# A change to a kernel

A Trainium2 kernel in Tile. Each change is traced through the code before it is run; then its result is given, and at the end why.

## The inputs

From the reference program:

~~~python
D_MODEL = 1024
BATCH = 1
SEQ = 512
DEPTH = 2
HEAD_DIM = 64
ATTN_SCALE = HEAD_DIM ** -0.5
ROPE_THETA = 10000.0
Q_BLOCK = 128
NEG_INF = -1e30
NORM_EPS = 1e-6
A_HEADS = D_MODEL // (4 * HEAD_DIM)
A_KV_HEADS = max(1, A_HEADS // 2)
A_WINDOW = 128
B_HEADS = D_MODEL // (4 * HEAD_DIM)
B_KV_HEADS = 1
CMP_STRIDE = 16
CMP_LEN = 2 * CMP_STRIDE
CMP_HIDDEN = 4 * HEAD_DIM
SLC_LEN = 64
SLC_TOPK = 16
NSA_WINDOW = 512
SLC_FORCED_SCORE = 1e9
C_HEAD_DIM = 128
C_HEADS = D_MODEL // (2 * C_HEAD_DIM)
CONV_WIDTH = 4
GDN_CHUNK = 64
D_FF_RAW = -(-8 * D_MODEL // 3)
D_FF = -(-D_FF_RAW // 256) * 256
A_Q = A_HEADS * HEAD_DIM
A_KV = A_KV_HEADS * HEAD_DIM
B_Q = B_HEADS * HEAD_DIM
B_KV = B_KV_HEADS * HEAD_DIM
B_GATES = 3 * B_HEADS
C_QK = C_HEADS * C_HEAD_DIM
MIX_WIDTH = A_Q + B_Q + C_QK
IN_SPLITS = (A_Q, A_KV, A_KV, B_Q, B_KV, B_KV, B_KV, B_KV, B_KV, B_KV, B_GATES, 3 * C_QK, C_QK, C_HEADS, C_HEADS)
IN_WIDTH = sum(IN_SPLITS)
_drawn_inputs = setup_inputs
def setup_inputs(seed: int = 0) -> dict:
    key = jax.random.key(seed)
    ks = jax.random.split(key, 24)
    f32 = jnp.float32
    L, D = DEPTH, D_MODEL
    cmp_in = CMP_LEN * HEAD_DIM
    def nrm(k, shape, scale):
        return jax.random.normal(k, shape, f32) * scale
    dt = jnp.exp(jax.random.uniform(ks[16], (L, C_HEADS), f32, math.log(1e-3), math.log(1e-1)))
    return {
        'x': nrm(ks[0], (BATCH, SEQ, D), 1.0),
        'c': nrm(ks[1], (BATCH, D), 1.0),
        'norm_mix': 1.0 + nrm(ks[2], (L, D), 0.1),
        'norm_ffn': 1.0 + nrm(ks[3], (L, D), 0.1),
        'ada_w': nrm(ks[4], (L, D, 6 * D), 0.5 * D ** -0.5),
        'ada_b': nrm(ks[5], (L, 6 * D), 0.01),
        'w_in': nrm(ks[6], (L, D, IN_WIDTH), D ** -0.5),
        'attn_sinks': nrm(ks[7], (L, A_HEADS), 1.0),
        'cmp_k_w1': nrm(ks[8], (L, cmp_in, CMP_HIDDEN), cmp_in ** -0.5),
        'cmp_k_w2': nrm(ks[9], (L, CMP_HIDDEN, HEAD_DIM), CMP_HIDDEN ** -0.5),
        'cmp_v_w1': nrm(ks[10], (L, cmp_in, CMP_HIDDEN), cmp_in ** -0.5),
        'cmp_v_w2': nrm(ks[11], (L, CMP_HIDDEN, HEAD_DIM), CMP_HIDDEN ** -0.5),
        'cmp_pe_k': nrm(ks[12], (L, CMP_LEN, HEAD_DIM), 0.1),
        'cmp_pe_v': nrm(ks[13], (L, CMP_LEN, HEAD_DIM), 0.1),
        'gdn_conv_w': nrm(ks[14], (L, CONV_WIDTH, 3 * C_QK), CONV_WIDTH ** -0.5),
        'gdn_A_log': jnp.log(jax.random.uniform(ks[15], (L, C_HEADS), f32, 1.0, 16.0)),
        'gdn_dt_bias': dt + jnp.log(-jnp.expm1(-dt)),
        'gdn_norm': 1.0 + nrm(ks[17], (L, C_HEAD_DIM), 0.1),
        'w_out': nrm(ks[18], (L, MIX_WIDTH, D), MIX_WIDTH ** -0.5),
        'w_gate_up': nrm(ks[19], (L, D, 2 * D_FF), D ** -0.5),
        'w_down': nrm(ks[20], (L, D_FF, D), D_FF ** -0.5),
        'final_norm': 1.0 + nrm(ks[21], (D,), 0.1),
    }
def setup_inputs(seed=0):
    import zlib
    import numpy as np
    out = dict(_drawn_inputs(seed))
    spreads = {}
    factors = {'ada_b': 3.952,
     'attn_sinks': 33.305,
     'cmp_k_w1': 5.295,
     'cmp_k_w2': 5.023,
     'cmp_pe_k': 8.0,
     'cmp_pe_v': 8.0,
     'gdn_A_log': 3.808,
     'gdn_norm': 3.222}
    for name, (base, spread) in spreads.items():
        noise = np.random.default_rng([zlib.crc32(name.encode()), seed]).standard_normal(out[name].shape)
        drawn = base * np.exp(spread * noise) if base else spread * noise
        out[name] = jnp.asarray(drawn.astype(out[name].dtype))
    for name, factor in factors.items():
        out[name] = (out[name] * factor).astype(out[name].dtype)
    return out
~~~

## The kernel

This version passes the check below. Parts that the changes do not touch are left out, as marked.

~~~python
from contextlib import ExitStack
import numpy as np
import concourse.bass as bass
import concourse.tile as tile
from concourse import mybir
F32 = mybir.dt.float32
F32R = mybir.dt.float32r
AF = mybir.ActivationFunctionType
OP = mybir.AluOpType
AX = mybir.AxisListType
PSUM = bass.MemoryType.PSUM
D = 1024
S = 512
DEPTH = 2
NK = 8
NB = 4
NH = 4
HD = 64
CD = 128
D_FF = 2816
NF = D_FF // 128
NCMP = 31
CMPW = 32
EPS = 1e-6
NEG = -1e30
SCALE = HD ** -0.5
AQ, AK, AV, BQ, BKC, BKS, BVS, BKW, BVW, CQKV, CZ, CAB = (
    0, 256, 384, 512, 768, 896, 960, 1024, 1088, 1164, 2700, 3212)
_CONST = {}
def _consts():
# ... lines 31 to 61 left out
    at, cols = {}, 0
    for name, a in parts.items():
        at[name] = (cols, a.shape[1])
        cols += a.shape[1]
    return np.ascontiguousarray(np.concatenate(list(parts.values()), axis=1)), at
CONSTS, CONST_AT = _consts()
def trunk(ctx, tc, I, out, dbg=None):
    nc = tc.nc
    V, A, G, T = nc.vector, nc.scalar, nc.gpsimd, nc.tensor
    dbg = dbg or {}
    cp = ctx.enter_context(tc.tile_pool(name="cp", bufs=1))
    xp = ctx.enter_context(tc.tile_pool(name="xp", bufs=1))
    b8 = ctx.enter_context(tc.tile_pool(name="b8", bufs=1))
    wr = ctx.enter_context(tc.tile_pool(name="wr", bufs=2))
    wp = ctx.enter_context(tc.tile_pool(name="wp", bufs=2))
    c8 = ctx.enter_context(tc.tile_pool(name="c8", bufs=1))
    ab = ctx.enter_context(tc.tile_pool(name="ab", bufs=3))
    s2 = ctx.enter_context(tc.tile_pool(name="s2", bufs=16))
    sm = ctx.enter_context(tc.tile_pool(name="sm", bufs=1))
    ps = ctx.enter_context(tc.tile_pool(name="ps", bufs=3, space=PSUM))
    BANKS = dict(mm=2, gd=2, tp=2, po=2)
    def P(tag, name):
        return ps.tile([128, 512], F32, tag=tag, name=name, bufs=BANKS[tag])
    SLOTS = dict(u=6, g=4, vn=1, ot=1, st=1, pt=2)
    SLOT_OF = dict(ssq="st", vn="vn", ot="ot", st="st", ptt="pt", ee="pt")
    for n in ("gsq", "dt", "td", "pq", "p64", "osq", "kd"):
        SLOT_OF[n] = "g"
    def S2(name, dt=F32):
        tag = SLOT_OF.get(name, "u")
        return s2.tile([128, 512], dt, tag=tag, name=name, bufs=SLOTS[tag])
    def B8(tag, name, shape=(128, 4, 512), dt=F32):
        n = int(np.prod(shape[1:]))
        t = b8.tile([128, 2048], dt, tag=tag, name=name)
        t = t[:, :n]
        if len(shape) == 3:
            t = t.rearrange("p (a b) -> p a b", a=shape[1])
        return t
    def small(name, n, bufs=2):
        return sm.tile([128, n], F32, tag=name, name=name, bufs=bufs)
    def mm(o, l, r, start=True, stop=True):
        return T.matmul(o, l, r, start=start, stop=stop)
    def view4(t):
        return t.rearrange("p (a b) -> p a b", a=4)
    cst = cp.tile([128, CONST_AT["eye16"][0]], F32, name="cst")
    def const(name):
        a, n = CONST_AT[name]
        return cst[:, a:a + n]
    ident = const("ident")
    nv = 113 + 8
    vrow = [S2(f"vrow{l}") for l in range(DEPTH)]
    vcol = [cp.tile([128, nv], F32, name=f"vcol{l}") for l in range(DEPTH)]
    mods = [cp.tile([128, 48], F32, name=f"mods{l}") for l in range(DEPTH)]
    na = [cp.tile([128, 8], F32, name=f"na{i}") for i in range(2 * DEPTH)]
    hsc = cp.tile([128, DEPTH, 12], F32, name="hsc")
    mhalf = cp.tile([128, 16], F32, name="mhalf")
    onesd = cp.tile([128, 2], F32, name="onesd")
    scol = cp.tile([128, 8], F32, name="scol")
    cst_ = [cp.tile([128, 128], F32, name=f"cs{j}") for j in range(2)]
    xws = [cp.tile([128, 2, 4, 32], F32, name=f"xw{j}") for j in range(2)]
    kc = cp.tile([128, 64], F32, name="kc")
    vcb = cp.tile([128, 2, 128], F32, name="vcb")
    for t in cst_ + xws + [kc, vcb]:
        G.memset(t, 0.0)
    def rows(ap, n):
        return ap.rearrange("(r c) -> r c", c=128)[:n]
    nc.sync.dma_start(cst[:, 0:128], I["consts"][:, 0:128])
    nc.sync.dma_start(vrow[0][113:121, :128], rows(I["c"][0], 8))
    def load_vrows(l):
        v = vrow[l]
        nc.sync.dma_start(v[0:8, :128], rows(I["norm_mix"][l], 8))
        nc.sync.dma_start(v[8:16, :128], rows(I["norm_ffn"][l], 8))
        nc.sync.dma_start(v[16:64, :128], rows(I["ada_b"][l], 48))
        nc.sync.dma_start(v[64:112, :128], I["gdn_conv_w"][l].rearrange("w (r c) -> (w r) c", c=128))
        nc.sync.dma_start(v[112:113, :128], rows(I["gdn_norm"][l], 1))
    load_vrows(0)
    xin = [B8(f"q{2 + j}", f"xin{j}", (128, 2, 1024)) for j in range(2)]
    for j in range(2):
        nc.sync.dma_start(xin[j], I["x"][0, 256 * j:256 * j + 256].rearrange("(b p) c -> p b c", p=128))
    V.memset(mhalf, -0.5)
    V.memset(onesd, 1.0 / D)
    def turn_vrows(l, n):
        p = P("tp", "pv")
        T.transpose(p[:, :n], vrow[l][0:n, :128], ident[0:n, 0:n])
        V.tensor_copy(vcol[l][:, :n], p[:, :n])
    turn_vrows(0, 121)
    A.activation(scol, vcol[0][:, 113:121], AF.Silu)
    def ada_raw():
        return wr.tile([128, 4, 512], F32, tag="wraw", name="araw")
    def ada_raw2():
        return ab.tile([128, 2, 512], F32, tag="ab", name="araw2")
    def ada(l, m, halves=(0, 1), tile_=ada_raw, eng=G):
        for half in halves:
            c0 = m * D + half * 512
            c = m * 8 + half * 4
            k = 0
            acc = None
            while k < NK:
                raw = tile_()
                nk = raw.shape[1]
                nc.sync.dma_start(raw, I["ada_w"][l, k * 128:(k + nk) * 128, c0:c0 + 512]
                                  .rearrange("(k p) c -> p k c", p=128))
                for kk in range(nk):
                    t = raw[:, kk]
                    if tile_ is ada_raw:
                        if k == 0:
                            acc = S2("acc")
                        o = acc
                    else:
                        o = t
                    if eng is V and k:
                        V.scalar_tensor_tensor(o, t, scol[:, k:k + 1], acc, op0=OP.mult, op1=OP.add)
                    elif eng is V:
                        V.tensor_scalar(o, t, scol[:, 0:1], None, op0=OP.mult)
                    elif k:
                        A.activation(t, t, AF.Copy, scale=scol[:, k:k + 1])
                        G.tensor_tensor(o, t, acc, op=OP.add)
                    else:
                        A.activation(o, t, AF.Copy, scale=scol[:, 0:1])
                    acc = o
                    k += 1
                yield
            p = P("tp", "pada")
            for j in range(4):
                T.transpose(p[:, j * 128:j * 128 + 128], acc[:, j * 128:j * 128 + 128], ident)
            V.tensor_reduce(mods[l][:, c:c + 4], view4(p), axis=AX.X, op=OP.add)
            V.tensor_add(mods[l][:, c:c + 4], mods[l][:, c:c + 4], vcol[l][:, 16 + c:20 + c])
            if m in (1, 4):
                i = 2 * l + (m == 4)
                g = (0 if m == 1 else 8) + half * 4
                V.scalar_tensor_tensor(na[i][:, half * 4:half * 4 + 4], mods[l][:, c:c + 4], 1.0, vcol[l][:, g:g + 4],
                                       op0=OP.add, op1=OP.mult)
    def run(g):
        for _ in g:
            pass
    HALF = (slice(0, 256), slice(256, 512))
    class Norm:
        def __init__(self, a, b, tags):
            self.a, self.b, self.tags = a, b, tags
            self.pre, self.ssq = None, S2("ssq")
        def add(self, k, sl=slice(0, 512), eng=V):
            if k == 0:
                A.activation(self.ssq[:, sl], xt[k][:, sl], AF.Square)
                return
            sq = S2("sq")
            A.activation(sq[:, sl], xt[k][:, sl], AF.Square)
            eng.tensor_tensor(self.ssq[:, sl], self.ssq[:, sl], sq[:, sl], op=OP.add)
        def stat(self, i):
            p = P("tp", "pstat")
            for b in range(2):
                mm(p[:, b:b + 1], self.ssq[:, i * 256 + b * 128:i * 256 + b * 128 + 128], onesd[:, 0:1])
            ms = small("ms", 2)
            V.tensor_scalar(ms, p[:, 0:2], EPS, None, op0=OP.add)
            rs = small("rs", 2)
            G.tensor_tensor(rs, ms, mhalf[:, 0:2], op=OP.pow)
            pb = P("po", "pbc")[:, 0:256]
            for b in range(2):
                mm(pb[:, b * 128:b * 128 + 128], rs[:, b:b + 1].to_broadcast([128, 128]), ident)
            return pb
# ... lines 220 to 236 left out
        def parts(self):
            return tuple([self.h[2 * (k // 4) + n][:, k % 4] for k in range(NK)] for n in (0, 1))
    MIX, FFN = ("h0", "h1", "q2", "q3"), ("h0", "h1", "h2", "h3")
    class Last:
        def add(self, k, sl, eng):
            pass
    def norm_mix(l):
        return Norm(na[2 * l], mods[l][:, 0:8], MIX)
    def norm_ffn(l):
        return Norm(na[2 * l + 1], mods[l][:, 24:32], FFN)
    xt = [xp.tile([128, 512], F32, name=f"x{k}") for k in range(NK)]
# ... lines 248 to 252 left out
    first = iter([(b8, t) for t in ("h0", "h1", "q0", "q1")] + [(c8, t) for t in ("ck", "cq", "cv", "cz")])
    def first_raw():
        pool, tag = next(first)
        return pool.tile([128, 4, 512], F32, tag=tag, name="araw")
    def vt_weights(l):
# ... lines 258 to 260 left out
        for k0, nk in ((0, 3), (3, 3), (6, 2)):
            raw = ab.tile([128, 1024], F32, tag="ab", name="rawt")[:, :nk * 276].rearrange("p (k c) -> p k c", k=nk)
# ... lines 263 to 285 left out
    def raw_piece(w, r0, nk, c0, n):
        raw = wr.tile([128, 2048], F32, tag="wraw", name="wraw")
        v = raw[:, :nk * n].rearrange("p (k c) -> p k c", k=nk)
        nc.sync.dma_start(v, w[r0:r0 + 128 * nk, c0:c0 + n].rearrange("(k p) c -> p k c", p=128))
        return v
    def split(src, to=None):
        nk, n = src.shape[1], src.shape[2]
        if to is not None:
            hi, lo = to
        else:
            hi, lo = (wp.tile([128, 1024], F32R, tag=t, name=t)[:, :nk * n].rearrange("p (k c) -> p k c", k=nk)
                      for t in ("whi", "wlo"))
        A.activation(hi, src, AF.Copy)
        V.tensor_tensor(lo, src, hi.bitcast(F32), op=OP.subtract)
        return hi, lo
    def product(p, w, r, c0=0, sl=slice(0, 512)):
        (wh, wl), (rh, rl) = w, r
        n = len(rh)
        for k in range(n):
            a, b = wh[:, k, c0:c0 + 128], wl[:, k, c0:c0 + 128]
            mm(p[:, sl], a, rh[k][:, sl], start=(k == 0), stop=False)
            mm(p[:, sl], a, rl[k][:, sl], start=False, stop=False)
            mm(p[:, sl], b, rh[k][:, sl], start=False, stop=(k == n - 1))
    def update(m, p, g, norm_, sl=slice(0, 512)):
        V.scalar_tensor_tensor(xt[m][:, sl], p[:, sl], g, xt[m][:, sl], op0=OP.mult, op1=OP.add)
        if norm_ is not None:
            norm_.add(m, sl, G if m < NK - 1 else V)
    def late():
        nc.sync.dma_start(cst[:, 128:], I["consts"][:, 128:CONST_AT["eye16"][0]])
        for l in range(DEPTH):
            for n, name in enumerate(("attn_sinks", "gdn_A_log", "gdn_dt_bias")):
                src = I[name]
                nc.sync.dma_start(hsc[:, l, 4 * n:4 * n + 4], bass.AP(
                    tensor=src.tensor, offset=src.offset + 4 * l, ap=[[0, 128], [1, 4]]))
        load_vrows(1)
        turn_vrows(1, 113)
    def halves(ms, tile_, then, n):
        for m in ms:
            tile_(0, m)
        after = then(0)
        for j, m in enumerate(ms):
            tile_(1, m)
            for _ in range(n if j else 1):
                next(after, None)
        run(after)
        run(then(1))
    def resident(i, k, n):
        t = c8.tile([128, 2, k, n], F32R, tag=("ck", "cq", "cv", "cz")[i], name="wres")
        return t[:, 0], t[:, 1]
    def layer(l, side, norm, vt):
        w_in = I["w_in"][l]
        vc, md = vcol[l], mods[l]
        def feed(n=2):
            for _ in range(n):
                next(side, None)
# ... lines 341 to 345 left out
        vtok = c8.tile([128, NB, 256], F32, tag="vtok", name="vtok")
# ... lines 347 to 364 left out
        A.activation(e, e, AF.Exp, scale=-1.0)
        z = small("spz", 16, 1)
        V.tensor_scalar(z, e, 2.0, None, op0=OP.add)
# ... lines 368 to 375 left out
        V.scalar_tensor_tensor(q, q, 1.0, z, op0=OP.add, op1=OP.mult)
        V.tensor_scalar(xa, xa, 0.0, None, op0=OP.max)
        V.scalar_tensor_tensor(xa, q, 2.0, xa, op0=OP.mult, op1=OP.add)
# ... lines 379 to 387 left out
        A.activation(eg, p[:, 0:48], AF.Exp)
        nca = small("nca", 16, 1)
        V.tensor_scalar(nca, p[:, 48:64], -1.0, None, op0=OP.mult)
        egc, esuf, eglast = eg[:, 0:16], eg[:, 16:32], eg[:, 32:48]
        ckv = {n: c8.tile([128, NH, S], F32, tag=n, name=n) for n in ("ck", "cq", "cv", "cz")}
        def conv(p, n, hd):
            ti = {"cq": 0, "ck": 4, "cv": 8}[n] + hd
            cw = [vc[:, 64 + 12 * w + ti:65 + 12 * w + ti] for w in range(4)]
            acc = S2("cacc")
            A.activation(acc, p, AF.Identity, scale=cw[3])
            for s in (1, 2, 3):
                V.scalar_tensor_tensor(acc[:, s:], p[:, :S - s], cw[3 - s], acc[:, s:], op0=OP.mult, op1=OP.add)
            if n != "cv":
                A.activation(ckv[n][:, hd], acc, AF.Silu)
                return
            A.activation(acc, acc, AF.Silu)
            p = P("gd", "pt")
            for c in range(NB):
                T.transpose(p[:, c * 128:c * 128 + 128], acc[:, c * 128:c * 128 + 128], ident)
            V.tensor_tensor(ckv[n][:, :, hd * 128:hd * 128 + 128], view4(p),
                            beta[:, :, hd:hd + 1].to_broadcast([128, 4, 128]), op=OP.mult)
        def pair(c0, then, first=None):
            raw = raw_piece(w_in, 0, NK, c0, 256) if first is None else first
            for j in range(2):
                w = split(raw[:, :, j * 128:j * 128 + 128])
                p = P("mm" if first is None else "gd", "pj")
                for sl in (slice(0, 512),) if first is None else HALF:
                    product(p, w, h, 0, sl)
                then(p, j)
                feed()
        def convs(n, off):
            for j in range(2):
                pair(CQKV + off + 256 * j, lambda p, i: conv(p, n, 2 * j + i), ck_raw if (n, j) == ("ck", 0) else None)
        convs("ck", 512)
        convs("cq", 0)
        ck, cq, cv, cz = ckv["ck"], ckv["cq"], ckv["cv"], ckv["cz"]
        ss = small("ss", 32, 1)
        def turn(src, c):
            p = P("gd", "pt")
            for hd in range(NH):
                T.transpose(p[:, hd * 128:hd * 128 + 128], src[:, hd, c * 128:c * 128 + 128], ident)
            return p
        def sumsq(p, dst, junk):
            A.activation(junk, p, AF.Square)
            V.tensor_reduce(dst, view4(junk), axis=AX.X, op=OP.add)
        for c in range(NB):
            p = turn(ck, c)
            j = S2("gsq")
            sumsq(p, ss[:, 4 * c:4 * c + 4], j)
            p = turn(cq, c)
            j = S2("gsq")
            sumsq(p, ss[:, 16 + 4 * c:20 + 4 * c], j)
        rr = small("rr", 32, 1)
        V.tensor_scalar(ss, ss, EPS, None, op0=OP.add)
        G.tensor_tensor(rr[:, 0:16], ss[:, 0:16], mhalf, op=OP.pow)
        G.tensor_tensor(rr[:, 16:32], ss[:, 16:32], mhalf, op=OP.pow)
        rk = rr[:, 0:16]
        cols = small("gcols", 80, 1)
        bneg, scn, kdc, rqs, qsc = (cols[:, 16 * n:16 * n + 16] for n in range(5))
        beta16 = small("beta16", 16, 1)
        V.tensor_copy(beta16.rearrange("p (b c) -> p b c", b=4), beta)
        V.scalar_tensor_tensor(bneg, rk, -1.0, beta16, op0=OP.mult, op1=OP.mult)
# ... lines 450 to 453 left out
        at = B8("q1", "at", (128, 16, 128))
        qk = B8("h2", "qk", (128, 16, 128))
        for c in range(NB):
# ... lines 457 to 462 left out
            V.tensor_tensor(view4(dt_), view4(p), const("mband")[:, 0:128].unsqueeze(1).to_broadcast([128, 4, 128]), op=OP.add)
            for hd in range(NH):
                i = 4 * c + hd
                d = dt_[:, hd * 128:hd * 128 + 128]
                A.activation(d, d, AF.Exp, bias=nca[:, i:i + 1])
            p = P("po", "pbr")
            for hd in range(NH):
                i = 4 * c + hd
                mm(p[:, hd * 128:hd * 128 + 128], bneg[:, i:i + 1].to_broadcast([128, 128]), ident)
            ee = S2("ee")
            V.tensor_tensor(ee, p, dt_, op=OP.mult)
            G.tensor_tensor(view4(dt_), view4(dt_), ident.unsqueeze(1).to_broadcast([128, 4, 128]), op=OP.add)
            for src, dst, f in ((ck, at, ee), (cq, qk, dt_)):
                p = P("gd", "pkk")
                for hd in range(NH):
                    mm(p[:, hd * 128:hd * 128 + 128], ck[:, hd, cs], src[:, hd, cs])
                for hd in range(NH):
                    i = 4 * c + hd
                    V.scalar_tensor_tensor(dst[:, i], p[:, hd * 128:hd * 128 + 128], rk[:, i:i + 1],
                                           f[:, hd * 128:hd * 128 + 128], op0=OP.mult, op1=OP.mult)
        convs("cv", 1024)
        for j in range(2):
            pair(CZ + 256 * j, lambda p, i, j=j: A.activation(cz[:, 2 * j + i], p, AF.Silu))
        lane = B8("q0", "lane", (128, 2048))
        al = lane[:, 0:512].rearrange("p (i j) -> p i j", i=16)
        a16 = lane[:, 512:768].rearrange("p (i j) -> p i j", i=16)
        xl = lane[:, 768:1024].rearrange("p (i c) -> p i c", i=16)
        pr = lane[:, 1024:1280].rearrange("p (i c) -> p i c", i=16)
        x2 = lane[:, 1280:1792].rearrange("p (x i c) -> p x i c", x=2, i=16)
        up = B8("h3", "up", (128, 16, 128))
        G.memset(up, 0.0)
        for r in range(4):
            s = slice(32 * r, 32 * r + 32)
            V.transpose(al[s].rearrange("p i (h m) -> p i h m", h=2), at[s, :, s].rearrange("p m (h i) -> p i h m", h=2))
        nc.sync.dma_start(lane[:, 768:1024], I["consts"][:, CONST_AT["eye16"][0]:])
# ... lines 498 to 500 left out
        for j in range(15):
            n = 15 - j
            G.tensor_tensor(pr[:, :n], a16[:, j + 1:, j:j + 1].to_broadcast([128, n, 16]),
                            xl[:, j:j + 1].to_broadcast([128, n, 16]), op=OP.mult)
            G.tensor_tensor(xl[:, j + 1:], xl[:, j + 1:], pr[:, :n], op=OP.add)
        for n, m_ in enumerate((m0, m1)):
# ... lines 507 to 525 left out
        V.tensor_tensor(td, p16, d16, op=OP.add)
# ... lines 527 to 563 left out
        och, ocl = B8("q0", "och", dt=F32R), B8("q1", "ocl", dt=F32R)
        st = None
        for c in range(NB):
            cs = slice(c * 128, c * 128 + 128)
            hs = [slice(hd * 128, hd * 128 + 128) for hd in range(NH)]
            r_ = cv[:, c]
            if c < NB - 1:
                p = turn(ck, c)
                kd = S2("kd")
                V.tensor_tensor(view4(kd), view4(p), kdc[:, 4 * c:4 * c + 4].unsqueeze(2).to_broadcast([128, 4, 128]),
                                op=OP.mult)
            if c:
                p = P("gd", "pks")
                for hd in range(NH):
                    mm(p[:, hs[hd]], ck[:, hd, cs], st[:, hs[hd]])
                for hd in range(NH):
                    i = 4 * c + hd
                    V.scalar_tensor_tensor(r_[:, hs[hd]], p[:, hs[hd]], scn[:, i:i + 1], r_[:, hs[hd]],
                                           op0=OP.mult, op1=OP.add)
            p = P("gd", "pvn")
            for hd in range(NH):
                mm(p[:, hs[hd]], up[:, 4 * c + hd], r_[:, hs[hd]])
            vn = S2("vn")
            A.activation(vn, p, AF.Copy)
            ot = S2("ot")
            if c:
                p = P("gd", "pqs")
                for hd in range(NH):
                    mm(p[:, hs[hd]], cq[:, hd, cs], st[:, hs[hd]])
                for hd in range(NH):
                    i = 4 * c + hd
                    A.activation(ot[:, hs[hd]], p[:, hs[hd]], AF.Identity, scale=qsc[:, i:i + 1])
            if c < NB - 1:
                p = P("gd", "psu")
                for hd in range(NH):
                    mm(p[:, hs[hd]], kd[:, hs[hd]], vn[:, hs[hd]])
                if c == 0:
                    st = S2("st")
                    V.tensor_copy(st, p)
                else:
                    for hd in range(NH):
                        i = 4 * c + hd
                        V.scalar_tensor_tensor(st[:, hs[hd]], st[:, hs[hd]], eglast[:, i:i + 1], p[:, hs[hd]],
                                               op0=OP.mult, op1=OP.add)
            p = P("gd", "pin")
            for hd in range(NH):
                mm(p[:, hs[hd]], qk[:, 4 * c + hd], vn[:, hs[hd]])
            for hd in range(NH):
                i = 4 * c + hd
                if c:
                    V.scalar_tensor_tensor(ot[:, hs[hd]], p[:, hs[hd]], rqs[:, i:i + 1], ot[:, hs[hd]],
                                           op0=OP.mult, op1=OP.add)
                else:
                    A.activation(ot[:, hs[hd]], p[:, hs[hd]], AF.Identity, scale=rqs[:, i:i + 1])
            j = S2("osq")
            so = small("so", 4)
            sumsq(ot, so, j)
            V.tensor_scalar(so, so, 1.0 / CD, EPS, op0=OP.mult, op1=OP.add)
            ro = small("ro", 4)
            G.tensor_tensor(ro, so, mhalf[:, 0:4], op=OP.pow)
            G.tensor_tensor(view4(ot), view4(ot), ro.unsqueeze(2).to_broadcast([128, 4, 128]), op=OP.mult)
            p = P("gd", "pot")
            for hd in range(NH):
                T.transpose(p[:, hs[hd]], ot[:, hs[hd]], ident)
            V.scalar_tensor_tensor(view4(j), view4(p), vc[:, 112:113], cz[:, :, cs], op0=OP.mult, op1=OP.mult)
            A.activation(och[:, :, cs], view4(j), AF.Copy)
            V.tensor_tensor(ocl[:, :, cs], view4(j), och[:, :, cs].bitcast(F32), op=OP.subtract)
        def rope(p, dst):
            w = S2("sw")
            for r in range(4):
                A.activation(w[32 * r:32 * r + 32], p[32 * (r ^ 1):32 * (r ^ 1) + 32], AF.Copy)
            V.tensor_tensor(dst, p, const("cos"), op=OP.mult)
            G.tensor_tensor(w, w, const("sin"), op=OP.mult)
            V.tensor_add(dst, dst, w)
        def stack_q(src, half, dst):
            a, b = (slice(0, 64), slice(64, 128)) if half == 0 else (slice(64, 128), slice(0, 64))
            A.activation(dst[a], src[a], AF.Copy)
            V.tensor_tensor(dst[b], src[a], dst[a].bitcast(F32), op=OP.subtract)
        def stack_k(src, half, hi, lo):
            a = slice(64 * half, 64 * half + 64)
            for b in (slice(0, 64), slice(64, 128)):
                A.activation(hi[b], src[a], AF.Copy)
            for b in (slice(0, 64), slice(64, 128)):
                V.tensor_tensor(lo[b], src[a], hi[a].bitcast(F32), op=OP.subtract)
        aq, bq, bqr = (ab.tile([128, 2, 512], F32, tag="ab", name=n) for n in ("aq", "bq", "bqr"))
        kvx = c8.tile([128, 2, 512], F32, tag="kvx", name="kvx")
        ksw = c8.tile([128, 512], F32, tag="ksw", name="ksw")
        akd = ab.tile([128, 2, 512], F32, tag="ab4", name="akd", bufs=1)
        def single(view, then):
            w = split(view)
            p = P("mm", "pj")
            product(p, w, h)
            then(p)
        def shifted(p):
            for j in range(2):
                src = p[64 * j:64 * j + 64]
                A.activation(kvx[0:64, j], src, AF.Copy)
                A.activation(kvx[64:128, j, 0:S - 1], src[:, 1:S], AF.Copy)
        def both(p, j):
            A.activation(bq[:, j], p, AF.Copy)
            rope(p, bqr[:, j])
        def rope_k(p):
            t = S2("kr")
            rope(p, t)
            for j in range(2):
                for b in range(2):
                    A.activation(akd[64 * b:64 * b + 64, j], t[64 * j:64 * j + 64], AF.Copy)
# ... lines 671 to 677 left out
        w2 = c8.tile([128, 2, 3, 64], F32, tag="w2", name="w2")
# ... lines 679 to 681 left out
        def squeeze(piece):
            raw = wr.tile([128, 2, 4, 256], F32, tag="wraw", name="craw")
# ... lines 684 to 697 left out
        raw2 = wr.tile([128, 2048], F32, tag="wraw", name="wraw")[:, :1024].rearrange("p (k c) -> p k c", k=8)
# ... lines 699 to 704 left out
        def rope_q(p, j):
            rope(p, aq[:, j])
            squeeze(2 + j)
# ... lines 708 to 722 left out
        for hd in range(NH):
            for j in range(2):
                mm(p[32 * hd:32 * hd + NCMP, 0:64], hct[:, j, 32:32 + NCMP], w2[:, j, 2], start=(j == 0), stop=(j == 1))
        for hd in range(NH):
# ... lines 727 to 729 left out
        def weights_t(pts, nkb):
            p, t = P("tp", "ppt"), S2("ptt")
            res = []
            for pt in pts:
                o = len(res) * nkb
                for kb in range(nkb):
                    T.transpose(p[:, (o + kb) * 128:(o + kb) * 128 + 128], pt[:, kb * 128:kb * 128 + 128], ident)
                res.append(t[:, o * 128:(o + nkb) * 128])
            n = len(pts) * nkb * 128
            A.activation(t[:, :n], p[:, :n], AF.Copy)
            return res
        def attend(score, order, qb, k0, mask, wgt, sink=None):
            n = (qb + 1 - k0) * 128
            mx, lsum = small("mx", 4, 4), small("lsum", 4, 4)
            pts = [None] * NH
            pack = 512 // n
            for i, hd in enumerate(order):
                if i % pack == 0:
                    pb, tb = P("mm", "psc"), S2("sc")
                p, t = (x[:, i % pack * n:i % pack * n + n] for x in (pb, tb))
                score(p, hd, slice(qb * 128, qb * 128 + 128), slice(k0 * 128, k0 * 128 + n))
                V.tensor_tensor_reduce(t, p, mask[:, mask.shape[1] - n:], 1.0, -3e38, OP.add, OP.max, mx[:, hd:hd + 1])
                pts[hd] = t
            nm = small("nm", 4, 4)
            if sink is not None:
                V.scalar_tensor_tensor(mx, sink, 1.0 / SCALE, mx, op0=OP.mult, op1=OP.max)
            V.tensor_scalar(nm, mx, -SCALE, None, op0=OP.mult)
            for hd in range(NH):
                A.activation(pts[hd], pts[hd], AF.Exp, bias=nm[:, hd:hd + 1], scale=SCALE,
                             accum_out=lsum[:, hd:hd + 1])
            if sink is not None:
                es = small("es", 4, 4)
                V.tensor_add(es, sink, nm)
                A.activation(es, es, AF.Exp)
                V.tensor_add(lsum, lsum, es)
            V.reciprocal(lsum, lsum)
            if wgt is not None:
                V.tensor_mul(lsum, lsum, wgt)
            for hd in range(NH):
                (V, G)[hd % 2].tensor_scalar(pts[hd], pts[hd], lsum[:, hd:hd + 1], None, op0=OP.mult)
            return pts
        def emit_o(po, j0, qb):
            v = po[:, 0:256].rearrange("p (a b) -> p a b", a=2)
            o = (slice(None), slice(j0, j0 + 2), slice(qb * 128, qb * 128 + 128))
            A.activation(abh[o], v, AF.Copy)
            V.tensor_tensor(abl[o], v, abh[o].bitcast(F32), op=OP.subtract)
        def mix_values(po, pts, nkb, val, start, stop):
            for j2 in range(2):
                two = pts[2 * j2:2 * j2 + 2]
                pt = weights_t(two, nkb) if nkb <= 2 else weights_t(two[:1], nkb) + weights_t(two[1:], nkb)
                for j in range(nkb):
                    for i in range(2):
                        mm(po[64 * i:64 * i + 64, 128 * j2:128 * j2 + 128], val(j, 2 * j2 + i),
                           pt[i][:, j * 128:j * 128 + 128],
                           start=(start and j2 == 0 and j == 0), stop=(stop and j2 == 1 and j == nkb - 1))
        bqs, bks, abh, abl = (B8(t, n, dt=F32R) for t, n in zip(MIX, ("bqs", "bks", "abh", "abl")))
        sink = hsc[:, l, 0:4]
        def score_a(p, hd, qs, ks):
            b = slice(64 * (hd % 2), 64 * (hd % 2) + 64)
            mm(p, aq[b, hd // 2, qs], akd[b, hd // 2, ks])
        for qb in range(NB):
            k0 = max(qb - 1, 0)
            pts = attend(score_a, (0, 2, 1, 3), qb, k0, const("mband"), None, sink)
            po = P("po", "poa")
            mix_values(po, pts, qb + 1 - k0, lambda j, hd: vtok[:, k0 + j, 64 * (hd // 2):64 * (hd // 2) + 64], True, True)
            emit_o(po, 0, qb)
        for hd in range(NH):
            stack_q(bqr[:, hd // 2], hd % 2, bqs[:, hd])
        for j in range(2):
            stack_k(ksw, j, bks[:, 2 * j], bks[:, 2 * j + 1])
        cm = const("cmask").rearrange("p (b n) -> p b n", b=NB)
        cvd = const("cvalid").rearrange("p (b n) -> p b n", b=NB)
        for qb in range(NB):
            qs_ = slice(qb * 128, qb * 128 + 128)
            pcs = P("mm", "pcs")
            for j in range(2):
                mm(pcs[:, 64 * j:64 * j + 64], bq[:, j, qs_], kc)
            t = cst_[qb % 2]
            t4 = t[:, 0:128].rearrange("p (a b) -> p a b", a=4)[:, :, 0:NCMP]
            V.tensor_tensor(t4, pcs[:, 0:128].rearrange("p (a b) -> p a b", a=4)[:, :, 0:NCMP],
                            cm[:, qb].unsqueeze(1).to_broadcast([128, 4, NCMP]), op=OP.add)
            mx, lsum = small("mx", 4, 4), small("lsum", 4, 4)
            V.tensor_reduce(mx, t4, axis=AX.X, op=OP.max)
            nm = small("nm", 4, 4)
            V.tensor_scalar(nm, mx, -SCALE, None, op0=OP.mult)
            for hd in range(NH):
                A.activation(t4[:, hd], t4[:, hd], AF.Exp, bias=nm[:, hd:hd + 1], scale=SCALE)
            V.tensor_tensor(t4, t4, cvd[:, qb].unsqueeze(1).to_broadcast([128, 4, NCMP]), op=OP.mult)
            V.tensor_reduce(lsum, t4, axis=AX.X, op=OP.add)
            V.tensor_scalar(lsum, lsum, 1e-30, None, op0=OP.max)
            V.reciprocal(lsum, lsum)
            V.tensor_mul(lsum, lsum, sg[:, qb, 0:4])
            V.tensor_tensor(t4, t4, lsum.unsqueeze(2).to_broadcast([128, 4, NCMP]), op=OP.mult)
            ptc, = weights_t([t], 1)
            po = P("po", "pob")
            for j in range(2):
                mm(po[:, 128 * j:128 * j + 128], vcb[:, j], ptc[:, 0:128], start=(j == 0), stop=False)
            for br in range(2):
                def score_b(p, hd, qs, ks):
                    mm(p, bqs[:, hd, qs], bks[:, 2 * br, ks], stop=False)
                    mm(p, bqs[:, hd, qs], bks[:, 2 * br + 1, ks], start=False)
                pts = attend(score_b, (0, 1, 2, 3), qb, 0, const("mfull"), sg[:, qb, 4 + 4 * br:8 + 4 * br])
                mix_values(po, pts, qb + 1, lambda j, hd: vtok[:, j, 128 + 64 * br:192 + 64 * br], False, br == 1)
            emit_o(po, 2, qb)
        oh = [abh[:, j] for j in range(4)] + [och[:, j] for j in range(4)]
        ol = [abl[:, j] for j in range(4)] + [ocl[:, j] for j in range(4)]
        norm = norm_ffn(l)
        for piece in range(2):
            raw = raw_piece(I["w_out"][l], 0, NK, 256 * piece, 256)
            for j in range(2):
                m = 2 * piece + j
                p = P(("mm", "gd")[j], "pw")
                product(p, split(raw[:, :, j * 128:j * 128 + 128]), (oh, ol))
                update(m, p, md[:, 16 + m:17 + m], norm)
        w = []
        for piece in range(2, 4):
            raw = raw_piece(I["w_out"][l], 0, NK, 256 * piece, 256)
            for j in range(2):
                w.append(split(raw[:, :, j * 128:j * 128 + 128], resident(len(w), 8, 128)))
        def last_tiles(i, m):
            p = P(("mm", "gd")[m % 2], "pw")
            product(p, w[m - 4], (oh, ol), 0, HALF[i])
            update(m, p, md[:, 16 + m:17 + m], norm, HALF[i])
        halves(range(4, NK), last_tiles, norm.finish, 3)
        return norm
    def ffn(l, side, norm, following, then):
# ... lines 856 to 858 left out
        def spare(n):
            return [ab.tile([128, 8, 128], F32R, tag="ab4" if n and q else "ab", bufs=1 if n and q else 3, name="wsp")
                    for q in range(2)]
        for g in range(6):
            f0, nt = max(4 * g - 2, 0), 4 if g else 2
            hh, hl = (B8(f"q{(g + 1) % 2 * 2 + j}", n, dt=F32R) for j, n in ((0, "fh"), (1, "fl")))
            for t0 in range(0, nt, 2):
                rg = raw_piece(wg, 0, NK, (f0 + t0) * 128, 256)
                ru = raw_piece(wg, 0, NK, D_FF + (f0 + t0) * 128, 256)
                for jobs in ((0, 1),) if f0 + t0 == 0 else ((0,), (1,)):
                    ws = {}
                    for j in jobs:
                        to = j and len(jobs) == 2
                        ws[j] = [split(q[:, :, j * 128:j * 128 + 128], spare(n) if to else None)
                                 for n, q in enumerate((rg, ru))]
                    for sl in HALF if len(jobs) == 2 else (slice(0, 512),):
                        for j in jobs:
                            t = t0 + j
                            pg, pu = P("mm", "pg"), P("gd", "pu")
                            product(pg, ws[j][0], h, 0, sl)
                            product(pu, ws[j][1], h, 0, sl)
                            s = S2("sil")[:, sl]
                            A.activation(s, pg[:, sl], AF.Silu)
                            V.tensor_tensor(s, s, pu[:, sl], op=OP.mult)
                            A.activation(hh[:, t, sl], s, AF.Copy)
                            V.tensor_tensor(hl[:, t, sl], s, hh[:, t, sl].bitcast(F32), op=OP.subtract)
                    for _ in range(2):
                        next(side, None)
            r = ([hh[:, t] for t in range(nt)], [hl[:, t] for t in range(nt)])
            if f0 + nt < NF:
                for c0 in range(0, D, 512):
                    raw = raw_piece(wd, f0 * 128, nt, c0, 512)
                    for c1 in range(0, 512, 256):
                        w = split(raw[:, :, c1:c1 + 256])
                        for c2 in (0, 128):
                            m = (c0 + c1 + c2) // 128
                            p = P("tp" if c2 else "po", "pd")
                            product(p, w, r, c2)
                            update(m, p, md[:, 40 + m:41 + m], None)
                    next(side, None)
                continue
            run(side)
            norm = following()
            w = []
            for c0 in range(0, D, 512):
                raw = raw_piece(wd, f0 * 128, nt, c0, 512)
                for c1 in range(0, 512, 256):
                    w.append(split(raw[:, :, c1:c1 + 256], resident(len(w), 4, 256)))
            def last_tiles(i, m):
                p = P(("po", "tp", "mm", "gd")[m % 4], "pd")
                product(p, w[m // 2], r, m % 2 * 128, HALF[i])
                update(m, p, md[:, 40 + m:41 + m], norm, HALF[i])
            halves(range(NK), last_tiles, lambda i: then(norm, i), 2)
        return norm
    def chain(*gens):
        for g in gens:
            yield from g
    def last(norm, i):
        if i == 0:
            fn = norm.fn = ab.tile([128, 1024], F32, tag="ab", name="fn")
# ... lines 919 to 921 left out
        for b in range(2 * i, 2 * i + 2):
            yield
            p2 = [P("mm", "pf"), P("gd", "pf")]
            for k in range(NK):
                T.transpose(p2[k // 4][:, 128 * (k % 4):128 * (k % 4) + 128], xt[k][:, b * 128:b * 128 + 128], ident)
            s = small("fs", 2)
            j = S2("fsq")
            for n in range(2):
                A.activation(j, p2[n], AF.Square, accum_out=s[:, n:n + 1])
            r = small("fr", 1)
            V.tensor_add(r, s[:, 0:1], s[:, 1:2])
            V.tensor_scalar(r, r, 1.0 / D, EPS, op0=OP.mult, op1=OP.add)
            G.tensor_tensor(r, r, mhalf[:, 0:1], op=OP.pow)
            o = ab.tile([128, 1024], F32, tag="ab", name="of")
            for n in range(2):
                V.scalar_tensor_tensor(o[:, 512 * n:512 * n + 512], p2[n], r[:, 0:1], fn[:, 512 * n:512 * n + 512],
                                       op0=OP.mult, op1=OP.mult)
            nc.sync.dma_start(out[0, b * 128:b * 128 + 128], o)
    for l in range(DEPTH):
        side = chain(*[ada(0, m, tile_=ada_raw2) for m in ((2, 4, 3, 5) if l == 0 else ())])
        norm = layer(l, side, norm, None if l else vt)
        run(side)
        if l < DEPTH - 1:
            side = chain(*[ada(n, m, tile_=ada_raw2) for n, m in ((1, 1), (1, 0), (1, 2), (1, 3), (1, 4), (1, 5))])
            norm = ffn(l, side, norm, lambda: norm_mix(l + 1), Norm.finish)
            run(side)
        else:
            ffn(l, iter(()), norm, Last, last)
_INS = ["x", "c", "norm_mix", "norm_ffn", "ada_w", "ada_b", "w_in", "attn_sinks", "cmp_k_w1", "cmp_k_w2", "cmp_v_w1",
        "cmp_v_w2", "cmp_pe_k", "cmp_pe_v", "gdn_conv_w", "gdn_A_log", "gdn_dt_bias", "gdn_norm", "w_out",
        "w_gate_up", "w_down", "final_norm"]
def kernel(**inputs):
    import concourse.bacc as bacc
    from concourse.bass_utils import run_bass_kernel_spmd
    nc = bacc.Bacc("TRN2", target_bir_lowering=False, num_devices=1, dynamic_dma_scratch_size=1024)
    arrays, aps = {}, {}
    for name in _INS:
        a = np.ascontiguousarray(inputs[name])
        arrays[f"in_{name}_dram"] = a
        aps[name] = nc.dram_tensor(f"in_{name}_dram", a.shape, mybir.dt.from_np(a.dtype), kind="ExternalInput").ap()
    arrays["consts_dram"] = CONSTS
    aps["consts"] = nc.dram_tensor("consts_dram", CONSTS.shape, F32, kind="ExternalInput").ap()
    out = nc.dram_tensor("out_0_dram", (1, S, D), F32, kind="ExternalOutput").ap()
# ... lines 965 to 969 left out
~~~

## The check

Each version is built for the chip and then run in the instruction-level simulator with its race detector on. The run must end, and the outputs must be finite and agree with the reference within bounds. A version can fail by a data race, a semaphore race, a deadlock, NaN or inf, wrong values, a read of memory that it has not written, or a refusal by the build. The simulator fills memory that was never written with NaN and refuses most reads of bytes that still belong to an earlier tile. Tile gives a tile its slot at its first write; tiles of one tag take their slots in the order in which the code first writes them, while other ready work may be reordered; a deadlock over slots is found when the kernel is built. The race detector takes semaphore waits and drains, with what follows from them, as order. Queue order serves between TensorE's matmuls and transposes, except in the row-tile case below; on another engine it does not order a compute instruction's write after an earlier compute instruction's read, whatever the distance. It also counts as data races, when nothing orders them, two engines on one PSUM bank and 32-partition quadrant, reads included; two matmuls from different row tiles of one tiling mode into one bank and quadrant; and two Pool instructions in which different Q7 cores both read or both write the same 16 partitions, the cores being counted from each operand's start partition. A wait on an engine's compute instruction covers its earlier compute instructions. Most reads of SBUF or PSUM bytes last written under another tensor's name are refused, padding included.

## Change 1, to the kernel above

~~~diff
--- before.py
+++ after.py
@@ -406,7 +406,7 @@
                 T.transpose(p[:, c * 128:c * 128 + 128], acc[:, c * 128:c * 128 + 128], ident)
             V.tensor_tensor(ckv[n][:, :, hd * 128:hd * 128 + 128], view4(p),
                             beta[:, :, hd:hd + 1].to_broadcast([128, 4, 128]), op=OP.mult)
-        def pair(c0, then, first=None):
+        def pair_(c0, then, first=None):
             raw = raw_piece(w_in, 0, NK, c0, 256) if first is None else first
             for j in range(2):
                 w = split(raw[:, :, j * 128:j * 128 + 128])
@@ -415,6 +415,9 @@
                     product(p, w, h, 0, sl)
                 then(p, j)
                 feed()
+                yield
+        def pair(*args):
+            run(pair_(*args))
         def convs(n, off):
             for j in range(2):
                 pair(CQKV + off + 256 * j, lambda p, i: conv(p, n, 2 * j + i), ck_raw if (n, j) == ("ck", 0) else None)
@@ -481,8 +484,6 @@
                     V.scalar_tensor_tensor(dst[:, i], p[:, hd * 128:hd * 128 + 128], rk[:, i:i + 1],
                                            f[:, hd * 128:hd * 128 + 128], op0=OP.mult, op1=OP.mult)
         convs("cv", 1024)
-        for j in range(2):
-            pair(CZ + 256 * j, lambda p, i, j=j: A.activation(cz[:, 2 * j + i], p, AF.Silu))
         lane = B8("q0", "lane", (128, 2048))
         al = lane[:, 0:512].rearrange("p (i j) -> p i j", i=16)
         a16 = lane[:, 512:768].rearrange("p (i j) -> p i j", i=16)
@@ -768,9 +769,9 @@
             for hd in range(NH):
                 (V, G)[hd % 2].tensor_scalar(pts[hd], pts[hd], lsum[:, hd:hd + 1], None, op0=OP.mult)
             return pts
-        def emit_o(po, j0, qb):
+        def emit_o(po, qb):
             v = po[:, 0:256].rearrange("p (a b) -> p a b", a=2)
-            o = (slice(None), slice(j0, j0 + 2), slice(qb * 128, qb * 128 + 128))
+            o = (slice(None), slice(2, 4), slice(qb * 128, qb * 128 + 128))
             A.activation(abh[o], v, AF.Copy)
             V.tensor_tensor(abl[o], v, abh[o].bitcast(F32), op=OP.subtract)
         def mix_values(po, pts, nkb, val, start, stop):
@@ -782,17 +783,25 @@
                         mm(po[64 * i:64 * i + 64, 128 * j2:128 * j2 + 128], val(j, 2 * j2 + i),
                            pt[i][:, j * 128:j * 128 + 128],
                            start=(start and j2 == 0 and j == 0), stop=(stop and j2 == 1 and j == nkb - 1))
-        bqs, bks, abh, abl = (B8(t, n, dt=F32R) for t, n in zip(MIX, ("bqs", "bks", "abh", "abl")))
         sink = hsc[:, l, 0:4]
         def score_a(p, hd, qs, ks):
             b = slice(64 * (hd % 2), 64 * (hd % 2) + 64)
             mm(p, aq[b, hd // 2, qs], akd[b, hd // 2, ks])
+        def cz_pairs():
+            for j in range(2):
+                yield from pair_(CZ + 256 * j, lambda p, i: A.activation(cz[:, 2 * j + i], p, AF.Silu))
+        cz_tiles = cz_pairs()
         for qb in range(NB):
             k0 = max(qb - 1, 0)
             pts = attend(score_a, (0, 2, 1, 3), qb, k0, const("mband"), None, sink)
             po = P("po", "poa")
             mix_values(po, pts, qb + 1 - k0, lambda j, hd: vtok[:, k0 + j, 64 * (hd // 2):64 * (hd // 2) + 64], True, True)
-            emit_o(po, 0, qb)
+            A.activation(aq[:, :, qb * 128:qb * 128 + 128], po[:, 0:256].rearrange("p (a b) -> p a b", a=2), AF.Copy)
+            for _ in range((1, 2, 1, 0)[qb]):
+                next(cz_tiles, None)
+        bqs, bks, abh, abl = (B8(t, n, dt=F32R) for t, n in zip(MIX, ("bqs", "bks", "abh", "abl")))
+        A.activation(abh[:, 0:2], aq, AF.Copy)
+        V.tensor_tensor(abl[:, 0:2], aq, abh[:, 0:2].bitcast(F32), op=OP.subtract)
         for hd in range(NH):
             stack_q(bqr[:, hd // 2], hd % 2, bqs[:, hd])
         for j in range(2):
@@ -830,7 +839,7 @@
                     mm(p, bqs[:, hd, qs], bks[:, 2 * br + 1, ks], start=False)
                 pts = attend(score_b, (0, 1, 2, 3), qb, 0, const("mfull"), sg[:, qb, 4 + 4 * br:8 + 4 * br])
                 mix_values(po, pts, qb + 1, lambda j, hd: vtok[:, j, 128 + 64 * br:192 + 64 * br], False, br == 1)
-            emit_o(po, 2, qb)
+            emit_o(po, qb)
         oh = [abh[:, j] for j in range(4)] + [och[:, j] for j in range(4)]
         ol = [abl[:, j] for j in range(4)] + [ocl[:, j] for j in range(4)]
         norm = norm_ffn(l)
~~~

### Trace

1. Hunks in order.
 (a) `pair` becomes generator `pair_`, with a `yield` after each tile; the new `pair(*args)` runs it to the end.
 (b) The two CZ pairs before `lane` are removed. They were the `cz` writes (pool c8, tag "cz"), with PSUM "mm", wr "wraw", wp "whi"/"wlo" and four `feed()` calls.
 (c) `emit_o` loses `j0` and always writes columns 2:4.
 (d) The allocation of `bqs, bks, abh, abl` (tags h0, h1, q2, q3) moves below the window-attention loop. `cz_pairs` is added, and the loop writes its output into `aq` and advances `cz_tiles` by 1, 2, 1, 0. After the loop `abh[:, 0:2]` and `abl[:, 0:2]` are filled from `aq`.
 (e) The last `emit_o` call loses its argument.

2. Generator plumbing. `convs` passes three positional arguments, the third being `ck_raw` or None, which `*args` carries. `run` drains all yields, so each convolution tile is still emitted at once. The late-bound `j` in the lambda of `convs` is read while its own trip is running. This hunk leaves the convolution work unchanged.

3. Does `cz_pairs` emit all four tiles? Each `pair_` yields twice, so there are four yields. At qb=0 one `next` gives j=0,i=0. At qb=1 two give j=0,i=1 and j=1,i=0. At qb=2 one gives j=1,i=1, and at qb=3 none is asked for. The lambda lacks `j=j`, but `yield from` keeps `j` at 0 until the first pair ends, so the indices `2 * j + i` are 0, 1, 2, 3. All four tiles get written and only an empty tail of the generator is left suspended.

4. Are the operands of those products alive? `product(p, w, h, 0, sl)` reads the norm parts in MIX tags h0, h1, q2, q3. `bqs`, `bks`, `abh`, `abl` take the same tags, and their allocation now stands after the loop. The printed B8 tiles in between use q0, q1, h2 and h3. The h tiles therefore stay whole.

5. Does writing into `aq` spoil later scores? At qb=1, `score_a` reads `aq[b, hd // 2, qs]` for columns 128:256 only; keys come from `akd`. The new copy then writes columns 128:256 of `aq`. At qb=2 queries come from 256:384, still intact. At qb=3 they come from 384:512. After four trips `aq` holds [128, 2, 512] of attention output, fully written. The source is PSUM columns 0:256, read by ScalarE and written to fp32 SBUF, which is legal. `mix_values` fills 64 partitions times two halves and two column groups, so all 128 partitions and 256 columns are present.

6. Is the hi/lo split equivalent? `abh[:, 0:2]` is rounded from fp32 `aq`, and `abl` is `aq` minus `abh`. The old `emit_o` did the same from PSUM. In the second loop `emit_o(po, qb)` writes `slice(2, 4)`, which matches the former `j0=2`. Every column of `abh` and `abl` is written before `oh` and `ol` are used, so the values agree.

7. Who reads `cz`, and when? The tile is made at `ckv = {n: c8.tile([128, NH, S], F32, tag=n, name=n) ...}`. The tile objects of different names do not share contents, so an earlier araw written under tag "cz" by `first_raw` is not this tile's data. The removed lines were the only printed writes to this `cz`.

8. Following the layer body downward from `convs("cv", 1024)`, the order is: `lane`, the triangular solve, `och, ocl = B8("q0", ...)`, then the recurrent loop `for c in range(NB)`. That loop sits at the body's own indentation, not inside a generator or a def, so it is traced on the spot. At c=0 it ends with
 `V.scalar_tensor_tensor(view4(j), view4(p), vc[:, 112:113], cz[:, :, cs], op0=OP.mult, op1=OP.mult)`.
 This reads `cz[:, :, 0:128]`; c=1 and c=2 read 128:256 and 256:384, and c=3 reads 384:512. `rope`, `attend`, `mix_values` and the window loop all come later in the text.

9. Could Tile move the later writes in front? Dependencies follow the order in which accesses are traced. A `cz` write traced after the read is a write-after-read, so the read comes first. Python creates the generator after the loop, and its first `next` happens after window trip qb=0. All 4 × 512 columns of `cz` are thus read before any instruction has written them, in layer 0 already. Lines 527 to 563 are left out; nothing printed suggests that they write `cz`, whose gate is produced only by the moved Silu.

10. What lies there physically? In layer 0 the tag's only slot last held `araw`, if `first_raw` reached it; otherwise it is untouched memory. In layer 1 it held `wres` from `resident` tiles. Each is another tile's bytes or unwritten bytes, and either is a refused read. Were the bytes accepted, the gate would be wrong as well, since `och` and `ocl` feed `w_out` directly.

11. Slots of `ab`, tag "ab", with 3 buffers: `aq`, `bq`, `bqr` fill all three until after the window loop. In layer 0 `feed()` draws `araw2` from the same tag. The side chain has 4 values of m × 2 halves × 4 loads = 32 yields. Printed feeds before `lane` were 16 tiles × 2 = 32; now they are 12 × 2 = 24. Eight loads can slip to the later pairs, where a load may wait for `aq`. A pending `pada` then stands before the next `ppt` in tag "tp", and the window loop must pass that to free `aq`.

12. That would be a slot cycle, found by the build. Whether it closes depends on feeds and pair calls in left-out lines, so it is possible but not settled. In layer 1 `side` is empty and the question does not arise.

13. PSUM. The cz tiles rotate through "mm" between `psc` tiles, and each is evacuated by its own Silu before the tag returns to it. "whi"/"wlo" and "wraw" have two buffers and short-lived users. No bank is shared by live tiles, so nothing is added here.

14. Weighing. The split, the `aq` reuse, the h lifetimes and the yield counts hold. The read of `cz` in the recurrent loop ahead of its only printed writer is certain on every schedule, since trace order fixes it. The `ab`/`tp` slot cycle is a second risk that would surface at build if the unseen feeds do not drain the side chain. The forecast is a failure, most likely as a read of memory not yet written under the name `cz`.

Verdict before the run: it reads memory that it has not written, or goes out of bounds (chance of passing: 3 in 100).

### Result

The version deadlocked.

~~~text
DeadlockException: Deadlock detected!
Tile araw2_2414 (needed by I-2415, InstDMACopy from kernel.py::161) is waiting for a slot of tag 'ab' of pool 'ab' (bufs=3); all of that tag's slots are held by aq_2039, araw2_2409, bq_2040.
Tile whi_3495 (needed by I-3497, InstActivation from kernel.py::298) is waiting for a slot of tag 'whi' (without tag= or offset=, a tile's tag is its name) of pool 'wp' (bufs=2); all of that tag's slots are held by whi_3429, whi_3460.
Tile pcs_2941 (needed by I-2942, InstMatmult from kernel.py::102) is waiting for a slot of tag 'mm' of pool 'ps' (bufs=2); all of that tag's slots are held by psc_2857, psc_2899.
Tile sc_2858 (needed by I-2861, InstCustomDveAnt from kernel.py::752) is waiting for a slot of tag 'u' of pool 's2' (bufs=6); all of that tag's slots are held by sc_2556, sc_2562, sc_2672, sc_2678, sc_2756, sc_2762.
Tile wraw_3908 (needed by I-3909, InstDMACopy from kernel.py::289) is waiting for a slot of tag 'wraw' (without tag= or offset=, a tile's tag is its name) of pool 'wr' (bufs=2); all of that tag's slots are held by wraw_3492, wraw_3906.
If the tiles on a line above must be live at the same time, raise bufs= for their tag or give some of them another tag.
  line 974, in kernel: with tile.TileContext(nc, schedule_with_timeline_sim=True) as tc, ExitStack() as ctx:
~~~

## Trying a fix

Steps 11 and 12 found this cycle: `araw2_2414` waits behind `aq_2039`, `araw2_2409` and `bq_2040`, with `pada` ahead of the `ppt` that frees `aq`. `feed(8)` restores the four removed feeds early. The `cz` read of steps 8 to 10 needs its gate after the window loop.

~~~diff
--- before.py
+++ after.py
@@ -485,4 +485,5 @@
                                            f[:, hd * 128:hd * 128 + 128], op0=OP.mult, op1=OP.mult)
         convs("cv", 1024)
+        feed(8)
         lane = B8("q0", "lane", (128, 2048))
         al = lane[:, 0:512].rearrange("p (i j) -> p i j", i=16)
@@ -563,5 +564,5 @@
                 mm(p[0:64, a], p64[j][64:128, a], up[64:128, 8 * j + a, 64:128])
             V.tensor_copy(up[0:64, 8 * j:8 * j + 8, 64:128], p[0:64])
-        och, ocl = B8("q0", "och", dt=F32R), B8("q1", "ocl", dt=F32R)
+        gdo = B8("q0", "gdo")
         st = None
         for c in range(NB):
@@ -627,7 +628,5 @@
             for hd in range(NH):
                 T.transpose(p[:, hs[hd]], ot[:, hs[hd]], ident)
-            V.scalar_tensor_tensor(view4(j), view4(p), vc[:, 112:113], cz[:, :, cs], op0=OP.mult, op1=OP.mult)
-            A.activation(och[:, :, cs], view4(j), AF.Copy)
-            V.tensor_tensor(ocl[:, :, cs], view4(j), och[:, :, cs].bitcast(F32), op=OP.subtract)
+            V.tensor_scalar(gdo[:, :, cs], view4(p), vc[:, 112:113], None, op0=OP.mult)
         def rope(p, dst):
             w = S2("sw")
@@ -803,4 +802,8 @@
         A.activation(abh[:, 0:2], aq, AF.Copy)
         V.tensor_tensor(abl[:, 0:2], aq, abh[:, 0:2].bitcast(F32), op=OP.subtract)
+        V.tensor_tensor(cz, cz, gdo, op=OP.mult)
+        och, ocl = B8("q0", "och", dt=F32R), B8("q1", "ocl", dt=F32R)
+        A.activation(och, cz, AF.Copy)
+        V.tensor_tensor(ocl, cz, och.bitcast(F32), op=OP.subtract)
         for hd in range(NH):
             stack_q(bqr[:, hd // 2], hd % 2, bqs[:, hd])
~~~

With 24 + 8 = 32 loads drawn before `lane`, no `araw2` load competes with `aq`, `bq` and `bqr`, and the moved feeds find nothing left. `gdo` takes the q0 slot that `och` had, and `och` follows it after its last read, so space is unchanged. Every `cz` column is written before the gate. The remaining risks are an unseen use of `och` or q0 in a left-out line, or a new cycle over "mm" or "u". A pass is likely. Chance of passing: 86 in 100.

The patched version passed the check.

The pass confirms the whole patch for the check; the patched version was not run on a chip. It cures the cycle by drawing the loads before `aq`, and moves the gate behind the `cz` writes, which no run tested alone. Given up are the loads' interleaving with the `cz` products and the gating per chunk. The 24 + 8 draws bring out all 32 loads before `lane`; draws in left-out lines ahead of it could only bring them out sooner. But `ada` yields after its last load and traces `pada` at the next draw. Where `lane` is reached after exactly 32 draws, the try's "the moved feeds find nothing left" is therefore not exact: the next draw still traces the last `pada`, and the `araw2` tile that holds `acc` keeps its slot of tag "ab" until then. That `pada` needs no further load, so it does not wait for `aq`. Which draw traces it depends on left-out lines.

## Why change 1 failed

The deciding rule, slots at first write and in code order, is the check's. Before the change, the feeds of the `cz` pairs stood ahead of the long-lived tiles of tag "ab", and `aq` needed no output of `weights_t` for its release. The message names the slots of "ab"; the part of `pada` and `ppt` is read from the code. For `cz` the rule is that a read traced before a write stays before it; the `cz` pairs then preceded the recurrent loop.

On a chip. The build stops while the instructions are being ordered, so no program exists and nothing reaches a chip.

The trace in hindsight. Step 11 counted 32 against 24 correctly and named the cycle, but step 12 left it "possible but not settled" and step 14 ranked it second. The left-out lines could have drained the side chain, so the printed code alone did not settle it, but it made the cycle the likelier outcome: eight loads are left by the printed feeds, and `aq` must outlive the window loop for `A.activation(abh[:, 0:2], aq, AF.Copy)`. Step 5 tested the values in `aq` and not its lifetime; formerly its last readers were the scores.

Step 11 also held `bqr` until after the loop. The message does not list it; likely `stack_q` ran early and its slot went to a load.

Step 14 put a refused read first, though a build that stops on slots never reaches a read in the simulator. The early `cz` read of steps 7 to 10 is a real second fault in the printed order, not reported by the run. The patched version does not have it: `V.tensor_tensor(cz, cz, gdo, op=OP.mult)` stands after the window loop.

To carry over. When a change moves work that also drives a side generator, recount the generator's steps against the feeds left before the next long-lived tiles of its tag, and recheck the lifetime of any tile reused as a destination. A slot cycle is met at build, before a read fault in the simulator.
